# A change to a kernel

A Trainium2 kernel in raw Bass. Each change is traced through the code before it is run; then its result is given, and at the end why.

## The inputs

From the reference program:

~~~python
D_MODEL = 2048
BATCH = 1
SEQ = 512
DEPTH = 1
DEC_BATCH = 1
DEC_SEQ = 256
PAST_LEN = 128
ATTN_HEADS = 16
ATTN_HEAD_DIM = 128
ATTN_WIDTH = ATTN_HEADS * ATTN_HEAD_DIM
DILATED_PATTERNS = ((128, 1), (512, 4), (2048, 16))
N_BUCKETS = 32
BUCKET_MAX_DIST = 1024
SSM_HEADS = 32
SSM_HEAD_DIM = 64
SSM_WIDTH = SSM_HEADS * SSM_HEAD_DIM
SSM_GROUPS = 4
SSM_HEADS_PER_GROUP = SSM_HEADS // SSM_GROUPS
SSM_STATE = 128
CONV_WIDTH = 5
CHUNK = 128
CONV_CH = SSM_WIDTH + 2 * SSM_GROUPS * SSM_STATE
MIX_WIDTH = ATTN_WIDTH + SSM_WIDTH
IN_COLS = 4 * ATTN_WIDTH + SSM_WIDTH + CONV_CH + 2 * SSM_HEADS
EPS = 1e-6
kernel_name = "hybrid_dilated_attn_ssd_encoder"
_drawn_inputs = setup_inputs
def setup_inputs(seed: int = 0) -> dict:
    key = jax.random.key(seed)
    ks = jax.random.split(key, 16)
    f32 = jnp.float32
    dt0 = jnp.exp(jax.random.uniform(ks[8], (DEPTH, SSM_HEADS), f32) * (math.log(0.1) - math.log(0.001))
                  + math.log(0.001))
    dt1 = jnp.exp(jax.random.uniform(ks[9], (DEPTH, SSM_HEADS), f32) * (math.log(0.1) - math.log(0.001))
                  + math.log(0.001))
    return {
        "x_prompt": jax.random.normal(ks[0], (BATCH, SEQ, D_MODEL), f32),
        "x_sample": jax.random.normal(ks[1], (DEC_BATCH, DEC_SEQ, D_MODEL), f32),
        "pre_norm_g": 1.0 + 0.1 * jax.random.normal(ks[2], (DEPTH, D_MODEL), f32),
        "w_in": jax.random.normal(ks[3], (DEPTH, D_MODEL, IN_COLS), f32) * D_MODEL ** -0.5,
        "rel_bias_table": 0.5 * jax.random.normal(ks[4], (N_BUCKETS, ATTN_HEADS), f32),
        "attn_norm_g": 1.0 + 0.1 * jax.random.normal(ks[5], (DEPTH, ATTN_WIDTH), f32),
        "conv_w": jax.random.normal(ks[6], (DEPTH, CONV_WIDTH, CONV_CH), f32) * CONV_WIDTH ** -0.5,
        "conv_b": 0.02 * jax.random.normal(ks[7], (DEPTH, CONV_CH), f32),
        "dt_bias_fwd": dt0 + jnp.log(-jnp.expm1(-dt0)),
        "dt_bias_bwd": dt1 + jnp.log(-jnp.expm1(-dt1)),
        "a_log_fwd": jnp.log(jax.random.uniform(ks[10], (DEPTH, SSM_HEADS), f32, 1.0, 16.0)),
        "a_log_bwd": jnp.log(jax.random.uniform(ks[11], (DEPTH, SSM_HEADS), f32, 1.0, 16.0)),
        "d_skip": 1.0 + 0.1 * jax.random.normal(ks[12], (DEPTH, SSM_HEADS), f32),
        "ssm_norm_g": 1.0 + 0.1 * jax.random.normal(ks[13], (DEPTH, SSM_WIDTH), f32),
        "w_out": jax.random.normal(ks[14], (DEPTH, MIX_WIDTH, D_MODEL), f32) * MIX_WIDTH ** -0.5,
        "post_norm_g": 1.0 + 0.1 * jax.random.normal(ks[15], (DEPTH, D_MODEL), f32),
    }
def setup_inputs(seed=0):
    import zlib
    import numpy as np
    out = dict(_drawn_inputs(seed))
    spreads = {}
    factors = {'conv_b': 2.956}
    for name, (base, spread) in spreads.items():
        noise = np.random.default_rng([zlib.crc32(name.encode()), seed]).standard_normal(out[name].shape)
        drawn = base * np.exp(spread * noise) if base else spread * noise
        out[name] = __import__('jax').numpy.asarray(drawn.astype(out[name].dtype))
    for name, factor in factors.items():
        out[name] = (out[name] * factor).astype(out[name].dtype)
    return out
~~~

## The kernel

This version passes the check below. Parts that the changes do not touch are left out, as marked.

~~~python
import math
from contextlib import ExitStack
import numpy as np
import concourse.bass as bass
from concourse import mybir
P = 128
D_MODEL = 2048
SEQ, DEC_SEQ = 512, 256
T = SEQ + DEC_SEQ
HEADS, HEAD_DIM = 16, 128
WINDOWS = ((128, 1), (512, 4), (2048, 16))
N_BUCKETS, BUCKET_MAX_DIST = 32, 1024
# ... lines 13 to 21 left out
HALF_T = T // 2
# ... lines 23 to 34 left out
ZX_V, ZX_ZA, ZX_ZS, ZX_XS, ZX_Q = 0, 16, 32, 48, 64
# ... lines 36 to 42 left out
PAIR_KINDS = {
    "vq": (P, (COL_V + WIN * P, COL_Q), ((ZX_V + WIN) * P, ZX_Q * P)),
    "v": (2 * P, tuple(COL_V + (WIN + n - 1) * P for n in range(2)), tuple((ZX_V + WIN + n - 1) * P for n in range(2))),
# ... lines 46 to 59 left out
SBUF_AT = 1152
# ... lines 61 to 104 left out
    rel = np.arange(BROW) - (SEQ - 1)
    count = sum(((rel % dil == 0) & (np.abs(rel) <= win // 2)).astype(np.int64) for win, dil in WINDOWS)
    hot = np.zeros((N_BUCKETS + 1, BROW), np.float32)
    hot[t5_bucket(rel), np.arange(BROW)] = 1.0
    hot[N_BUCKETS] = np.where(count > 0, np.log(np.maximum(count, 1)), NEG)
    return sq, hot
def encoder(nc, x_prompt, x_sample, pre_g, w_in, rel_table, attn_g, conv_w, conv_b, dtb_f, dtb_b,
            alog_f, alog_b, d_skip, ssm_g, w_out, post_g, squares, hots,
            zx_scr, y12_scr, t_scr, u_scr, brow_scr, strip_scr, loc_scr, er_scr, cb_scr, y_prompt, y_sample):
    f32, f32r = mybir.dt.float32, mybir.dt.float32r
    ALU, ACT, AX = mybir.AluOpType, mybir.ActivationFunctionType, mybir.AxisListType
    ds = bass.ds
    ctx = ExitStack()
    with ctx:
        place = [SBUF_AT]
        def sb(name, shape, dt=f32):
            n = 4
            for d in shape[1:]:
                n *= d
            place[0] += n
            return nc.alloc_sbuf_tensor_at(name, shape, dt, offset=place[0] - n)
        def sem(name):
            return ctx.enter_context(nc.semaphore(name))
        h_hi = sb("h_hi", [P, KT * T], f32r)
        h_lo_at = place[0]
        h_lo = sb("h_lo", [P, KT * T], f32r)
        h_lo_f = nc.alloc_sbuf_tensor_at("h_lo_f", [P, KT * T], f32, offset=h_lo_at)
        w_raw = sb("w_raw", [P, NCH, KC * P])
        w_hi = sb("w_hi", [P, NCH, KC * P], f32r)
        w_lo = sb("w_lo", [P, NCH, KC * P], f32r)
        qk_at = place[0]
        q_hi, q_lo, k_hi, k_lo = (sb(n, [P, T], f32r) for n in ("q_hi", "q_lo", "k_hi", "k_lo"))
        raw_qk = nc.alloc_sbuf_tensor_at("raw_qk", [P, 4 * T], f32, offset=qk_at)
# ... lines 138 to 143 stand in the diff
        skip_cols = sb("skip_cols", [P, SSM_TILES])
        loc_ssum = sb("loc_ssum", [P, 2 * TT * 64])
        loc_cols = loc_ssum[:, 0:TT * 64]
        coef = sb("coef", [P, PAIRS * 32])
        osq_sum = sb("osq_sum", [P, T])
        cur = sb("cur", [P, 128])
        tap_cur, bias_cur = cur[:, 0:5], cur[:, 5:6]
        mx, nmx, lsum, rinv = (cur[:, 84 + 6 * i:90 + 6 * i] for i in range(4))
        ssq, rx = cur[:, 108:114], cur[:, 114:120]
        stage_at = place[0]
        stage = sb("stage", [P, STAGE])
        T_LO, T_HI = (0, 3072, 7560), (10632, 16776, 13704)
        t_lo, t_hi = ([nc.alloc_sbuf_tensor_at(f"t{r + 1}_{n}", [P, HT], f32r, offset=stage_at + 4 * at)
                       for r, at in enumerate(ats)] for n, ats in (("lo", T_LO), ("hi", T_HI)))
        w_flat = w_raw[:, :, :].rearrange("p a b -> p (a b)")
        raw_a, raw_b, raw_c, raw_d, raw_e = (
            stage[:, 6144:6144 + HW], raw_qk[:, 0:HW], raw_qk[:, HW:2 * HW], raw_qk[:, 2 * HW:3 * HW],
            w_flat[:, 0:HW])
        c1_buf, c2_buf = w_flat[:, HW:HW + T], osq_sum[:, :]
        win_buf = (osq_sum[:, :], raw_qk[:, HW:HW + T])
        at = [0]
        def carve(n):
            at[0] += n
            assert at[0] <= STAGE
            return stage[:, at[0] - n:at[0]]
        XW = T + 8
        xs_raw = carve(XW)
        vT, v_tok, za, xsT, zs = (carve(T) for _ in range(5))
        strip = carve(STRIP)
        probs = carve(4 * SEQ)
        probs_s = carve(2 * DEC_SEQ)
        pT = carve(4 * SEQ)
        pT_s = carve(2 * DEC_SEQ)
        sqT = carve(XW)
        decay = carve(4 * T)
        er = carve(2 * T)
        x_tok = carve(T)
        cb = carve(PAIRS * P + 2 * T)
        conv = sqT
        xsc = pT[:, 0:PAIRS * P]
        part_at = lambda name, n, at: nc.alloc_sbuf_tensor_at(name, [P, n], f32r, offset=stage_at + 4 * at)
        v_lo, v_hi = part_at("v_lo", T, XW), part_at("v_hi", T, XW + T)
        PROBS_AT = XW + 5 * T + STRIP
# ... lines 187 to 192 stand in the diff
        s0 = (TT + 1) * D_MODEL
        par_a, par_b = stage[0:120, s0:s0 + P], stage[0:72, s0 + P:s0 + 2 * P]
        table = stage[0:33, s0 + 2 * P:s0 + 2 * P + 16]
        hot = stage[0:33, s0 + 512:s0 + 512 + BROW]
        brow = stage[0:16, s0 + 2048:s0 + 2048 + BROW]
        bc_raw = [decay[:, 0:XW], decay[:, XW:2 * XW]]
        bc_conv = [decay[:, 2 * XW:3 * XW], er[:, 0:XW]]
        X_TOK = at[0] - (PAIRS * P + 2 * T) - T
        BC_LO = (stage_at + 4 * 6144, stage_at + 4 * X_TOK)
        BC_HI = (qk_at, qk_at + 4 * 2 * HW)
        bcT = [stage[:, 6144:6144 + T], x_tok]
        bcT_lo, bcT_hi = ([nc.alloc_sbuf_tensor_at(f"bcT_{n}{q}", [P, T], f32r, offset=ats[q])
                           for q in range(2)] for n, ats in (("lo", BC_LO), ("hi", BC_HI)))
        BC_PASSES = ((bcT_hi[0], bcT_hi[1]), (bcT_hi[0], bcT_lo[1]), (bcT_lo[0], bcT_hi[1]))
        dtT = pT[0:64, 0:T]
        W6 = TT * 64
        dx, du, dz, dz2, dp = (pT[:, T:T + W6], pT[:, T + W6:T + 2 * W6], pT[:, T + 2 * W6:T + 3 * W6],
                               probs_s[:, 0:W6], pT_s[:, 0:W6])
        dt_nat, log_dt = du, dz
        by_head = lambda t: t.rearrange("p (q d h c) -> p d c q h", q=16, d=2, h=2, c=TT)
        by_chunk = lambda t: t.rearrange("p (c d q h) -> p d c q h", c=TT, d=2, q=16, h=2)
        coef4 = coef[:, :].rearrange("p (q r h) -> p r q h", q=16, r=PAIRS, h=2)
        dtb_row, a_row = sqT[:, 0:64], sqT[:, 64:128]
        skip_row = sqT[:, 128 + W6:128 + W6 + 32]
        loc_rows = x_tok[0:64, :]
        er_rows = xsT[0:64, 0:T]
        adt = sqT[:, 128:128 + W6]
        MG = GRP * T
        m_hi = [h_hi[:, i * MG:(i + 1) * MG] for i in range(2)]
        m_lo = [h_lo[:, i * MG:(i + 1) * MG] for i in range(2)]
# ... lines 223 to 238 left out
        s_tmp = nc.alloc_sbuf_tensor_at("s_tmp", [P, MG], f32, offset=SBUF_AT)
        s_sum = [s_tmp[:, i * AW:(i + 1) * AW].rearrange("p (k t) -> p k t", k=GRP) for i in range(2)]
        u_buf = (raw_qk[:, 0:MG], stage[:, TT * D_MODEL + 2 * WG:TT * D_MODEL + 2 * WG + MG], h_lo_f[:, 0:MG])
        U_OF = ((0, 1), (0, 2), (0, 1))
        u_tokens = lambda n, th: u_buf[n].rearrange("p (k t) -> p k t", k=GRP)[:, :, th * HALF_T:(th + 1) * HALF_T]
        w2_first = w_raw[:, :, :].rearrange("p a b -> p (a b)")
        w2_second = w2_first
        w2_first = stage[:, 0:WG]
        u_first = [raw_qk[:, k * T:(k + 1) * T] for k in range(GRP)]
        usq = w2_second[:, 0:T]
        diag_att = w2_second[:, T:2 * T]
        diag_ssm = (w2_second[:, 2 * T:2 * T + HALF_T], stage[:, TT * D_MODEL + 2 * WG + MG:TT * D_MODEL + 2 * WG + MG + HALF_T])
        r_att_row = osq_sum[:, :]
        usq_first = (strip[:, 0:T], zs)
        ssum = loc_ssum[:, :]
        g_row = w_raw[:, :, :].rearrange("p a b -> p (a b)")
        x_back = [stage[:, TT * D_MODEL + i * D_MODEL:TT * D_MODEL + (i + 1) * D_MODEL] for i in (2, 0, 1)]
        XB = len(x_back)
        fin_junk = loc_ssum[:, 0:NBW]
        r_cur = coef[:, 0:3 * TT].rearrange("p (a t) -> p a t", a=3)
        fin = coef[:, 3 * TT:(NB + 7) * TT].rearrange("p (a t) -> p a t", t=TT)
        fin_parts, fin_sum, fin_mean, fin_rms = fin[:, 0:NB + 1, :], fin[:, NB + 1, :], fin[:, NB + 2, :], fin[:, NB + 3, :]
        STAT_FIRST, STAT_ATT, STAT_SECOND, STAT_THIRD, STAT_LAST = range(5)
        r_of = lambda j: r_cur[:, min(j, 2), :]
        r_plain = lambda s: r_of(STAT_ATT if s else STAT_FIRST)
        ps = ctx.enter_context(nc.psum_tensor("ps", [P, 8, 512], f32))
        x_in = [sem(f"x_in{t}") for t in range(TT)]
        small_in, hot_in, brow_out = sem("small_in"), sem("hot_in"), sem("brow_out")
        strip_out = sem("strip_out")
        row_in = sem("row_in")
        x_squared, x_ms, x_root, x_rinv, x_scaled = (sem(n) for n in (
            "x_squared", "x_ms", "x_root", "x_rinv", "x_scaled"))
        cols_ready, cols_read, brow_ready, brow_read = (sem(n) for n in (
            "cols_ready", "cols_read", "brow_ready", "brow_read"))
        table_ones = sem("table_ones")
        w_zeroed = sem("w_zeroed")
        xt_done, h_hi_done, h_lo_done = sem("xt_done"), sem("h_hi_done"), sem("h_lo_done")
        w_in_s = [sem(f"w_in{c}") for c in range(NCH)]
        w_hi_done, w_lo_done, w_used = sem("w_hi_done"), sem("w_lo_done"), sem("w_used")
        raw_in = [sem(f"raw_in_{n}") for n in "abcd"]
        wsum_done, half_done, snap_done, comb_done, c21_done = (sem(n) for n in (
            "wsum_done", "half_done", "snap_done", "comb_done", "c21_done"))
        c1_out, c2_out, win_out = sem("c1_out"), sem("c2_out"), [sem(f"win_out{i}") for i in range(2)]
        y12_out, y12_in, y12_back = sem("y12_out"), sem("y12_in"), sem("y12_back")
        t_sum, t_hi_done, t_lo_done = sem("t_sum"), sem("t_hi_done"), sem("t_lo_done")
        v_in, xs_in, za_in, zs_in, z_silu = (sem(n) for n in ("v_in", "xs_in", "za_in", "zs_in", "z_silu"))
        qk_hi_done = sem("qk_hi_done")
        tile_done, tile_out = sem("tile_done"), sem("tile_out")
        q0_in, q0_out = sem("q0_in"), sem("q0_out")
        pads = sem("pads")
        bc_conved, bc_silu, bc_hi_done, bc_lo_done, pcb_ready, pcb_read, cb_stored = (sem(n) for n in (
            "bc_conved", "bc_silu", "bc_hi_done", "bc_lo_done", "pcb_ready", "pcb_read", "cb_stored"))
        dt_log, dt_out, dtt_ready, dt_exp_arg, dt_exp, a_exp, adt_ready = (sem(n) for n in (
            "dt_log", "dt_out", "dtt_ready", "dt_exp_arg", "dt_exp", "a_exp", "adt_ready"))
        cum_ready, loc_read, rows_read, coef_exp, coef_done = (sem(n) for n in (
            "cum_ready", "loc_read", "rows_read", "coef_exp", "coef_done"))
        rows_stored = sem("rows_stored")
        strip_in, decay_in, er_in, cb_in = sem("strip_in"), sem("decay_in"), sem("er_in"), sem("cb_in")
        scores_ready, sscores_ready, pt_ready, pts_ready, pv_ready, vt_ready = (sem(n) for n in (
            "scores_ready", "sscores_ready", "pt_ready", "pts_ready", "pv_ready", "vt_ready"))
        biased, negmax, probs_exp, normed, pt_out, pt_lo_done, pts_out, pts_lo_done, v_lo_done = (sem(n) for n in (
            "biased", "negmax", "probs_exp", "normed", "pt_out", "pt_lo_done", "pts_out", "pts_lo_done", "v_lo_done"))
        o_out, o_sq, att_gated, ua_stored, vt_out = (sem(n) for n in (
            "o_out", "o_sq", "att_gated", "ua_stored", "vt_out"))
        conved, xs_silu, xt_ready, xt_out, xsc_done, decay_arg, decay_exp, wmat_done = (sem(n) for n in (
            "conved", "xs_silu", "xt_ready", "xt_out", "xsc_done", "decay_arg", "decay_exp", "wmat_done"))
        off_ready, off_read, diag_ready, diag_read, y_gated, ys_stored = (sem(n) for n in (
            "off_ready", "off_read", "diag_ready", "diag_read", "y_gated", "ys_stored"))
        dve_seq = sem("dve_seq")
# ... lines 308 to 587 left out
        def _(pe):
            pe.wait_ge(small_in, 16 * 6)
            nc.tensor.transpose(ps[:, 7, 0:120], par_a, ident[0:120, 0:120])
            nc.tensor.transpose(ps[:, 7, 128:200], par_b, ident[0:72, 0:72]).then_inc(cols_ready, 1)
# ... lines 592 to 605 left out
            for half in range(2):
                for k in range(KT):
# ... lines 608 to 610 left out
                    for q in range(3):
# ... lines 612 to 614 left out
                        last = nc.tensor.transpose(ps[:, 2 + n % TURN, q * P:(q + 1) * P],
                                                   x_rows[t][:, k * P:(k + 1) * P], ident)
# ... lines 617 to 694 left out
            def dt_transposes():
                pe.wait_ge(dt_out, 1)
                pe.wait_ge(brow_read, 2)
                for c in range(TT):
                    last = nc.tensor.transpose(ps[:, 5, c * 64:(c + 1) * 64], dtT[:, c * P:(c + 1) * P],
                                               ident[0:64, 0:64])
# ... lines 701 to 727 left out
                last.then_inc(cum_ready, 1)
            biases_by_distance()
            bc_tiles(0, None)
            with pe.Fori(0, SSM_GROUPS - 1) as g:
                bc_tiles(g + 1, g)
            QK_PASSES = ((q_hi, k_hi), (q_hi, k_lo), (q_lo, k_hi))
            def slot(s, a, i):
                if a is not None and s == 0:
                    pe.wait_ge(tile_out, tile_of(a, K) + 1)
                    if isinstance(a, int) and a == 0:
                        pe.wait_ge(q0_out, 1)
                    pe.wait_ge(v_lo_done, 2 * a + 2)
                    if not isinstance(a, int) or a > 0:
                        pe.wait_ge(diag_read, a)
                    for t in range(PCH):
                        for n, (q, k) in enumerate(QK_PASSES):
                            last = nc.tensor.matmul(ps[:, 4 + t, :], q[:, t * P:(t + 1) * P], k[:, 0:SEQ],
                                                    start=(n == 0), stop=(n == 2))
                        last.then_inc(scores_ready, 1)
                if a is not None and s == 1:
                    pe.wait_ge(biased, 6 * a + 1)
                    for t in range(2):
                        for n, (q, k) in enumerate(QK_PASSES):
                            last = nc.tensor.matmul(ps[:, 4, t * DEC_SEQ:(t + 1) * DEC_SEQ],
                                                    q[:, SEQ + t * P:SEQ + (t + 1) * P], k[:, SEQ:T],
                                                    start=(n == 0), stop=(n == 2))
                    last.then_inc(sscores_ready, 1)
                if a is not None and s == 2:
                    pe.wait_ge(normed, 6 * a + 4)
# ... lines 757 to 764 stand in the diff
                    pe.wait_ge(pt_lo_done, 4 * a + 1)
                    for b in range(2):
                        for t in range(2):
                            o = b * DEC_SEQ
                            last = nc.tensor.transpose(
                                ps[:, 4, o + t * P:o + (t + 1) * P],
                                probs_s[:, t * DEC_SEQ + b * P:t * DEC_SEQ + (b + 1) * P], ident)
                    last.then_inc(pts_ready, 1)
                if a is not None and s == 3:
                    pe.wait_ge(pt_lo_done, 4 * a + 4)
                    for b in range(PCH):
                        for n, (v, p) in enumerate(((v_hi, pT_hi), (v_hi, pT_lo), (v_lo, pT_hi))):
                            last = nc.tensor.matmul(ps[:, 5, :], v[:, b * P:(b + 1) * P], p[:, b * SEQ:(b + 1) * SEQ],
                                                    start=(b == 0 and n == 0), stop=(b == PCH - 1 and n == 2))
                    last.then_inc(pv_ready, 1)
                if a is not None and s == 4:
                    pe.wait_ge(pts_lo_done, a + 1)
                    for b in range(2):
                        for n, (v, p) in enumerate(((v_hi, pTs_hi), (v_hi, pTs_lo), (v_lo, pTs_hi))):
                            last = nc.tensor.matmul(ps[:, 6, 0:DEC_SEQ], v[:, SEQ + b * P:SEQ + (b + 1) * P],
                                                    p[:, b * DEC_SEQ:(b + 1) * DEC_SEQ],
                                                    start=(b == 0 and n == 0), stop=(b == 1 and n == 2))
                    last.then_inc(pv_ready, 1)
                if a is not None and s == 4:
                    pe.wait_ge(xs_silu, a + 1)
                    for half, bank in ((0, 7), (1, 4)):
                        for q in range(3):
                            c = 3 * half + q
                            last = nc.tensor.transpose(ps[:, bank, q * P:(q + 1) * P],
                                                       xsT[:, c * P:(c + 1) * P], ident)
                        last.then_inc(xt_ready, 1)
                if a is not None and s == 6:
                    pe.wait_ge(o_out, 2 * a + 2)
                    pe.wait_ge(xsc_done, a + 1)
                    pe.wait_ge(cb_in, 16 * (a // 4) + 16)
                    if i is not None:
                        pe.wait_ge(v_lo_done, 2 * i + 2)
                    for sample in (False, True):
                        for d, lc, sc0, n, pair0 in RUNS:
                            if (lc >= PCH) != sample:
                                continue
                            b, o = (7, lc - PCH) if sample else ((6, lc) if d == 0 else (5, lc + 1))
                            for q in range(n):
                                pr = pair0 + q
                                last = nc.tensor.matmul(ps[:, b, o * P:(o + 1) * P], xsc[:, pr * P:(pr + 1) * P],
                                                        cb[:, pr * P:(pr + 1) * P], start=(q == 0),
                                                        stop=(q == n - 1))
                        last.then_inc(off_ready, 1)
                if a is not None and s == 7:
                    pe.wait_ge(off_read, 2 * a + 1)
                    pe.wait_ge(wmat_done, a + 1)
                    for c in range(TT):
                        b, o = (5, c) if c < PCH else (6, c - PCH)
                        for h in range(2):
                            last = nc.tensor.matmul(
                                ps[64 * h:64 * h + 64, b, o * P:(o + 1) * P],
                                x_tok[:, c * P + 64 * h:c * P + 64 * h + 64],
                                decay[:, h * T + c * P:h * T + (c + 1) * P], start=True, stop=True)
                        if c in (PCH - 1, TT - 1):
                            last.then_inc(diag_ready, 1)
                if i is not None and s == v_step(i):
                    pe.wait_ge(v_in, 16 * i + 16)
                    if a is not None:
                        pe.wait_ge(o_out, 2 * a + 2)
                    for half, bank in ((0, 5), (1, 6)):
                        for q in range(3):
                            c = 3 * half + q
                            last = nc.tensor.transpose(ps[:, bank, q * P:(q + 1) * P],
                                                       vT[:, c * P:(c + 1) * P], ident)
                        last.then_inc(vt_ready, 1)
            for s in range(2 * WIN):
                j, half = divmod(s, 2)
                gemm_half(win_chunk(NCH * j), PRO_TILES + j, (1 + j) % 2, half,
                          (lambda: cb_sample(SSM_GROUPS - 1)) if s == 3 else None)
                if s == 2:
                    cb_prompt(SSM_GROUPS - 1)
            def block_half(p, pp, n, bank, hh, hl, start, last):
                pe.wait_ge(w_lo_done, half_of(p, n) + 1)
                for kk in range(KC):
                    k = (n % 2) * KC + kk
                    w_h, w_l = (w[:, n_slot(n, pp), kk * P:(kk + 1) * P] for w in (w_hi, w_lo))
                    for q, (w, h) in enumerate(((w_h, hh), (w_h, hl), (w_l, hh))):
                        ins = nc.tensor.matmul(ps[:, bank, 0:HALF_T], w, h(k),
                                               start=(start and kk == 0 and q == 0), stop=(last and kk == KC - 1 and q == 2),
                                               skip_group_check=True)
                ins.then_inc(half_done, 1)
            def of_h(t, kh, th):
                return lambda k: t[:, (kh * HK + k) * T + th * HALF_T:(kh * HK + k) * T + (th + 1) * HALF_T]
            def of_t(t, r):
                return lambda k: t[r][:, k * HALF_T:(k + 1) * HALF_T]
            def block_product(p, pp, q, b, right, start, t_lo=()):
                hh, hl = right
                for half in range(2):
                    n = 2 * q + half
                    if t_lo:
                        pe.wait_ge(t_lo_done, t_lo[half])
                    block_half(p, pp, n, bank_of(pp, b), hh, hl, start and half == 0, half == 1)
            y11, y21, y22 = ((of_h(h_hi, *kt), of_h(h_lo, *kt)) for kt in ((0, 0), (1, 0), (1, 1)))
            t1, t3 = ((of_t(t_hi, r), of_t(t_lo, r)) for r in (0, 2))
            t2, t4 = (of_t(t_hi, 1), of_h(h_lo, 0, 1)), (of_h(h_hi, 0, 1), of_t(t_lo, 1))
            def pair(p, pp):
                first = isinstance(p, int) and p == 0
# ... lines 867 to 905 left out
            def part(par, slot, bank, t, at=0, n=NBW):
                for k in range(GRP):
                    for p, (m, w) in enumerate(((m_hi, w2_hi), (m_hi, w2_lo), (m_lo, w2_hi))):
                        last = nc.tensor.matmul(
                            ps[:, bank, 0:n], m[par][:, k * T + t * P:k * T + (t + 1) * P],
# ... lines 911 to 913 left out
            def sums_of_squares(j):
# ... lines 915 to 926 left out
                bank, at = (6, 0) if j == STAT_FIRST else (7, HALF_T)
                for t in range(TT):
                    last = nc.tensor.matmul(ps[:, bank, at + t:at + t + 1], src[:, t * P:(t + 1) * P], ones[:, 0:1],
# ... lines 930 to 953 left out
            def block_unit(step, p, i):
# ... lines 955 to 958 left out
                bank = i if chained else 6 + i % 2
# ... lines 960 to 973 left out
                for k in range(GRP):
# ... lines 975 to 981 left out
                    for q, (m, w) in enumerate(((m_h, w_h), (m_h, w_l), (m_l, w_h))):
                        last = nc.tensor.matmul(ps[:, bank, :], m, w, skip_group_check=True,
# ... lines 984 to 1036 left out
        def _(act):
# ... lines 1038 to 1183 left out
                    act.dma_start(er[64 * h:64 * h + 64, :].rearrange("p (d n) -> p d n", d=2)[:, :, P:T],
                                  er_scr.rearrange("(d h) t -> d (h t)", d=2)[:, (2 * a + h) * T + P:(2 * a + h + 1) * T]
                                  .partition_broadcast(64)).then_inc(er_in, 16)
                if a % 4 == 0:
                    act.dma_start(cb, cb_scr[a // 4 * P:(a // 4 + 1) * P, :]).then_inc(cb_in, 16)
            def load_strip(i):
                act.wait_ge(strip_out, 64 * (i // 2) + 64)
                act.dma_start(strip, strip_scr[i * P:(i + 1) * P, :]).then_inc(strip_in, 16)
            def load_zx(dst, base, i, done):
                act.dma_start(dst, zx_scr[(i + base) * P:(i + base + 1) * P, :]).then_inc(done, 16)
            def load_xs(i):
                row = (i + ZX_XS) * P
                act.dma_start(xs_raw[:, 2:2 + SEQ], zx_scr[row:row + P, 0:SEQ]).then_inc(xs_in, 16)
                act.dma_start(xs_raw[:, 6 + SEQ:6 + T], zx_scr[row:row + P, SEQ:T]).then_inc(xs_in, 16)
            def square_first(k):
                if k == 1:
                    act.wait_ge(u_first_in, 16)
                    act.wait_ge(biased, 6 * HEADS)
                    act.wait_ge(y_gated, HEADS - 1)
                if k == 3:
                    act.wait_ge(usq_added, 2)
                nc.scalar.activation(usq_first[(k + 1) % 2], u_first[k], ACT.Square).then_inc(usq_done, 1)
            def store_att(a):
                act.wait_ge(att_gated, a + 1)
                act.dma_start(u_scr[a * P:(a + 1) * P, :], oT).then_inc(ua_stored, 16)
            def store_y(a):
                act.wait_ge(y_gated, a + 1)
                act.dma_start(u_scr[(a + HEADS) * P:(a + HEADS + 1) * P, :], y).then_inc(ys_stored, 16)
            def step(s, a, i, ip=0):
                if a is None and s == 0:
                    act.wait_ge(pads, 3)
                    act.dma_start(raw_qk[:, T:2 * T], zx_scr[ZX_Q * P:(ZX_Q + 1) * P, :]).then_inc(q0_in, 16)
                    load_zx(vT, ZX_V, 0, v_in)
                    load_xs(0)
                    load_strip(0)
                    load_zx(za, ZX_ZA, 0, za_in)
                    load_zx(zs, ZX_ZS, 0, zs_in)
                    load_decays(0)
                if a is not None and s == 0:
                    act.wait_ge(negmax, 2 * a + 1)
                    for t in range(PCH):
                        nc.scalar.activation(probs[:, t * SEQ:(t + 1) * SEQ], probs[:, t * SEQ:(t + 1) * SEQ], ACT.Exp,
                                             bias=nmx[:, t:t + 1], accum_out=lsum[:, t:t + 1]).then_inc(probs_exp, 1)
                    if a > 0:
                        store_y(a - 1)
                        load_decays(a)
                        if i is not None:
                            load_zx(zs, ZX_ZS, a, zs_in)
                if a is not None and s == 1:
                    act.wait_ge(negmax, 2 * a + 2)
                    if i is not None:
                        load_strip(i)
                    for t in range(2):
                        nc.scalar.activation(probs_s[:, t * DEC_SEQ:(t + 1) * DEC_SEQ],
                                             probs_s[:, t * DEC_SEQ:(t + 1) * DEC_SEQ], ACT.Exp,
                                             bias=nmx[:, PCH + t:PCH + t + 1],
                                             accum_out=lsum[:, PCH + t:PCH + t + 1]).then_inc(probs_exp, 1)
                if a is not None and s == 2:
                    for b in range(PCH):
                        act.wait_ge(pt_ready, 4 * a + b + 1)
                        nc.scalar.activation(pT_hi[:, b * SEQ:(b + 1) * SEQ], ps[:, 4 + b, :], ACT.Copy
                                             ).then_inc(pt_out, 1)
                if a is None and s == 5:
                    act.wait_ge(q0_in, 16)
                    nc.scalar.activation(q_hi[:, :], raw_qk[:, T:2 * T], ACT.Copy, scale=Q_SCALE).then_inc(qk_hi_done, 1)
                if a is not None and i is not None and s == 3:
                    tile_ready(tile_of(i, Q))
                    act.wait_ge(sscores_ready, a + 1)
                    tile_hi(parity_of(ip, Q), q_hi, Q_SCALE)
                if a is not None and s == 3:
                    act.wait_ge(pts_ready, a + 1)
                    nc.scalar.activation(pTs_hi[:, :], ps[:, 4, :], ACT.Copy).then_inc(pts_out, 1)
                    if i is None:
                        square_first(1)
                        square_first(2)
                    silu_of_xs(a)
                    if i is not None:
                        load_xs(i)
                        silu_of_gates(a)
                    else:
                        tile_ready(tile_of(HEADS, 0))
                        tile_into(tile_of(HEADS, 0), parity_of(0, 0), za, ACT.Silu)
                    act.wait_ge(pv_ready, 2 * a + 1)
                    nc.scalar.activation(oT[:, 0:SEQ], ps[:, 5, :], ACT.Copy).then_inc(o_out, 1)
                    exp_of_decays(a)
                if a is not None and s == 4:
                    act.wait_ge(pv_ready, 2 * a + 2)
                    nc.scalar.activation(oT[:, SEQ:T], ps[:, 6, 0:DEC_SEQ], ACT.Copy).then_inc(o_out, 1)
                    if i is not None:
                        load_zx(vT, ZX_V, i, v_in)
                if a is not None and s == 4:
                    for half, bank in ((0, 7), (1, 4)):
                        act.wait_ge(xt_ready, 2 * a + half + 1)
                        nc.scalar.activation(x_tok[:, half * HALF_T:(half + 1) * HALF_T], ps[:, bank, 0:HALF_T],
                                             ACT.Copy).then_inc(xt_out, 1)
                    act.wait_ge(o_out, 2 * a + 2)
                    act.wait_ge(xs_silu, a + 1)
                    nc.scalar.activation(sqT[:, 0:T], oT, ACT.Square).then_inc(o_sq, 1)
                if i is not None and s == v_step(i):
                    for half, bank in ((0, 5), (1, 6)):
                        act.wait_ge(vt_ready, 2 * i + half + 1)
                        nc.scalar.activation(v_hi[:, half * HALF_T:(half + 1) * HALF_T], ps[:, bank, 0:HALF_T],
                                             ACT.Copy).then_inc(vt_out, 1)
                    if i + 2 < HEADS:
                        for part in range(2):
                            make_strips(i // 2 * 2 + 2, 2 * (i % 2) + part)
                if a is not None and s == 5:
                    store_att(a)
                    if i is not None and i + 1 < HEADS:
                        load_zx(za, ZX_ZA, i, za_in)
                if i is not None and s == 7:
                    tile_ready(tile_of(i, K))
                    tile_hi(parity_of(ip, K), k_hi, 1.0)
            def t_hi_of(n, dst, src):
                act.wait_ge(t_sum, n)
                nc.scalar.activation(dst, src, ACT.Copy).then_inc(t_hi_done, 1)
            def half_hi(p, pp, n):
                src = (raw_a, raw_e, raw_a, raw_c, raw_b, raw_c, raw_d)[n // 2][:, (n % 2) * KC * P:(n % 2 + 1) * KC * P]
                if n // 2 in (0, 3, 6):
                    act.wait_ge(raw_in[{0: 0, 3: 2, 6: 3}[n // 2]], 16 * p + 16)
                else:
                    act.wait_ge(wsum_done, 4 * p + {1: 1, 2: 3, 4: 2, 5: 4}[n // 2])
                if isinstance(p, int) and HP * p + n < NCH:
# ... lines 1307 to 1438 left out
            def diagonals(j, n, halves):
# ... lines 1440 to 1444 left out
                for t in range(TT):
                    at = t % (TT // 2) * P
                    last = nc.scalar.activation(halves[t // (TT // 2)][:, at:at + P], ident, ACT.Copy,
# ... lines 1448 to 1530 left out
        def _(dve):
# ... lines 1532 to 1537 left out
            def copy(dst, src):
                return nc.vector.tensor_copy(dst, src)
# ... lines 1540 to 1558 left out
            copy(conv_cols[:, :], ps[:, 7, 0:120]).then_inc(cols_read, 1)
            copy(vec_cols[:, :], ps[:, 7, 128:200]).then_inc(cols_read, 1)
# ... lines 1561 to 1575 left out
            def biases_out():
                for n in range(2):
                    dve.wait_ge(brow_ready, n + 1)
                    copy(brow[:, n * 512:(n + 1) * 512], ps[0:16, 4 + n, :]).then_inc(brow_read, 1)
# ... lines 1580 to 1597 left out
            def bc_conv_step(g):
                taps = conv_cols[:, :].rearrange("p (k t) -> p k t", k=CONV_W)
                for q in range(2):
                    tile = 2 * g + q
                    ct = 16 + 4 * q + g
                    did(copy(tap_cur, taps[:, :, ds(ct, 1)].rearrange("p k t -> p (k t)")))
                    did(copy(bias_cur, convb_cols[:, ds(ct, 1)]))
# ... lines 1605 to 1613 left out
            def cb_out(g, sample):
                own = cb[:, PAIRS * P:].rearrange("p (d c n) -> p d c n", d=2, c=TT)
                for bank in ((4,) if sample else (4, 5, 6, 7)):
                    dve.wait_ge(pcb_ready, 5 * g + (5 if sample else bank - 3))
                    srcs = (PCH, PCH + 1) if sample else (bank - 4,)
                    for sc in srcs:
                        base = (sc - PCH) * DEC_SEQ if sample else 0
                        first = PCH if sample else 0
                        for d in range(2):
                            o = base + (sc - first) * P
                            last = nc.vector.tensor_tensor(own[:, d, sc, :], ps[:, bank, o:o + P], tri_incl[d],
                                                           ALU.mult)
                        for d, lc, sc0, n, pair0 in RUNS:
                            if sc0 <= sc < sc0 + n:
                                pr, o = pair0 + sc - sc0, base + (lc - first) * P
                                last = copy(cb[:, pr * P:(pr + 1) * P], ps[:, bank, o:o + P])
# ... lines 1630 to 1663 left out
            def locs_and_coefs():
# ... lines 1665 to 1673 left out
                for h in range(2):
                    part = slice(64 * h, 64 * h + 64)
                    did(copy(skip_cols[part, :], skip_row[part, :].rearrange("p (t h) -> p h t", h=2)[:, h, :]))
# ... lines 1677 to 1768 left out
            def step(s, a, i, ip=0):
# ... lines 1770 to 1783 left out
                if i is not None and s == v_step(i):
                    for half, bank in ((0, 5), (1, 6)):
                        part = slice(half * HALF_T, (half + 1) * HALF_T)
                        dve.wait_ge(vt_out, 2 * i + half + 1)
                        nc.vector.tensor_tensor(v_lo[:, part], ps[:, bank, 0:HALF_T], v_hi[:, part].bitcast(f32), ALU.subtract
# ... lines 1789 to 1791 left out
                if s == 0:
# ... lines 1793 to 1795 left out
                    for t in range(PCH):
                        o = SEQ - P - t * P
                        dve.wait_ge(scores_ready, PCH * a + t + 1)
                        nc.vector.tensor_tensor_reduce(
                            out=probs[:, t * SEQ:(t + 1) * SEQ], in0=ps[:, 4 + t, :], in1=strip[:, o:o + SEQ],
# ... lines 1801 to 1805 left out
                if s == 1:
# ... lines 1807 to 1809 left out
                    for t in range(PCH):
                        nc.vector.tensor_scalar(probs[:, t * SEQ:(t + 1) * SEQ], probs[:, t * SEQ:(t + 1) * SEQ],
# ... lines 1812 to 1964 left out
                        halves(12)
                halves(13)
            def pair(p, pp):
                for n in range(HP):
                    if n == 2:
                        wsum_e(p)
                        wsum_b(p)
                    if n == 3:
                        wsum_a(p)
                    if n == 8:
                        wsum_c(p)
                    half_lo(p, pp, n)
                    if n == 0:
                        combine(p - 1, 1 - pp, 2, 12, 3, c1_buf[:, HALF_T:T])
                    if n == 10:
                        combine(p, pp, 1, 8, 1, c1_buf[:, 0:HALF_T])
                    if n == 12:
                        combine(p, pp, 0, 10, 2, c2_buf[:, HALF_T:T])
            first_pair()
            pair(1, 1)
            with dve.Fori(1, NP // 2) as g:
                pair(2 * g, 0)
                pair(2 * g + 1, 1)
            split_lo(chunk_of(0, NCH + 0), 0)
            combine(NP - 1, LAST_PP, 2, 12, 3, c1_buf[:, HALF_T:T])
            split_lo(chunk_of(0, NCH + 1), 1)
            dve.wait_ge(half_done, HTOT)
            dve.wait_ge(y12_in, 32)
            copy(h_block(h_lo, 0, 1), stage[:, T_LO[0]:T_LO[0] + HT].rearrange("p (k t) -> p k t", t=HALF_T)
                 ).then_inc(y12_back, 1)
            split_lo(chunk_of(0, NCH + 2), 2)
            split_lo(chunk_of(0, NCH + 3), 3)
            dve.wait_ge(y12_back, 2)
            nc.vector.memset(xs_raw[:, 0:2], 0.0)
            nc.vector.memset(xs_raw[:, 2 + SEQ:6 + SEQ], 0.0)
            nc.vector.memset(xs_raw[:, 6 + T:8 + T], 0.0).then_inc(pads, 1)
            dve.wait_ge(c2_out, 16 * NP)
            did(nc.vector.memset(osq_sum[:, :], 0.0))
            def iteration(i, ip, a):
                for s in range(NCH if a is None else 0, IT_CHUNKS):
                    m = s + NCH
                    if s <= 1:
                        step(s, a, i, ip)
                    split_lo(chunk_of(i, m), m % NCH)
                    if s > 1:
                        step(s, a, i, ip)
            iteration(0, 0, None)
            for i in range(1, HEADS):
                iteration(i, i % 2, i - 1)
            def w2_split(u):
                dve.wait_ge(w2_hi_done, u)
                nc.vector.tensor_tensor(w2_lo[w2_slot(u)], w2_raw[u % 2] if u >= 2 else w2_second,
                                        w2_hi[w2_slot(u)].bitcast(f32),
                                        ALU.subtract).then_inc(w2_lo_done, 1)
            def split_first_parts(k):
                dve.wait_ge(w2_piece_hi, k + 1)
                nc.vector.tensor_tensor(w2_lo[0][:, k * NBW:(k + 1) * NBW], w2_first[:, k * NBW:(k + 1) * NBW],
                                        w2_hi[0][:, k * NBW:(k + 1) * NBW].bitcast(f32), ALU.subtract
                                        ).then_inc(w2_piece_lo, 1)
                dve.wait_ge(m_hi_done, k + 1)
                kt = STEP_GROUPS[0] * GRP + k
                nc.vector.scalar_tensor_tensor(
                    m_lo[0][:, k * T:(k + 1) * T], u_first[k], mix_cols[:, kt:kt + 1],
                    m_hi[0][:, k * T:(k + 1) * T].bitcast(f32), ALU.mult, ALU.subtract).then_inc(m_lo_done, 1)
# ... lines 2029 to 2061 left out
            def mean_and_root(j):
# ... lines 2063 to 2065 left out
                bank, at = (6, 0) if j == STAT_FIRST else (7, HALF_T)
                nc.vector.tensor_scalar(r_of(j), ps[:, bank, at:at + TT], 1.0 / (D_MODEL if j == STAT_ATT else GRP * P), EPS,
# ... lines 2068 to 2108 left out
            def add_unit(step, p, i):
                n = (step * PHASES + p) * PHASE_UNITS + i
                nbp, t = divmod(i, TT // 2)
                bank = i if p % 2 == 0 else 6 + i % 2
# ... lines 2113 to 2117 left out
                for th, nh, turned in PHASE_OUT[p]:
                    o = (t + th * (TT // 2)) * D_MODEL + nh * HALF_N + nbp * NBW
                    ins = nc.vector.tensor_tensor(acc[:, o:o + NBW], acc[:, o:o + NBW], ps[:, bank, :],
# ... lines 2121 to 2252 left out
~~~

## The check

Each version is built for the chip and then run in the instruction-level simulator with its race detector on. The run must end, and the outputs must be finite and agree with the reference within bounds. A version can fail by a data race, a semaphore race, a deadlock, NaN or inf, wrong values, a read of memory that it has not written, or a refusal by the build. The simulator fills memory that was never written with NaN and refuses most reads of bytes that still belong to an earlier tile.

## Change 1, to the kernel above

~~~diff
--- before.py
+++ after.py
@@ -138,6 +138,7 @@
         sq_c = sb("sq_c", [P, 6 * P])
         ident, tri_f, tri_b, stri_f, stri_b, ones = (sq_c[:, i * P:(i + 1) * P] for i in range(6))
         tri_incl, tri_strict = (tri_f, tri_b), (stri_f, stri_b)
+        ident_r = nc.alloc_sbuf_tensor_at("ident_r", [P, P], f32r, offset=place[0] - 4 * 6 * P)
         conv_cols = sb("conv_cols", [P, CONV_W * 24])
         vec_cols = sb("vec_cols", [P, 72])
         convb_cols, pre_cols, mix_cols = vec_cols[:, 0:24], vec_cols[:, 24:40], vec_cols[:, 40:72]
@@ -187,6 +188,7 @@
         pT_lo, pTs_lo = part_at("pT_lo", 4 * SEQ, PROBS_AT), part_at("pTs_lo", 2 * DEC_SEQ, PROBS_AT + 4 * SEQ)
         PT_AT = PROBS_AT + 4 * SEQ + 2 * DEC_SEQ
         pT_hi, pTs_hi = part_at("pT_hi", 4 * SEQ, PT_AT), part_at("pTs_hi", 2 * DEC_SEQ, PT_AT + 4 * SEQ)
+        probs_r = part_at("probs_r", 4 * SEQ, PROBS_AT)
         oT, ytmp, ytmp_s, y = probs[:, 0:T], probs[:, T:2 * T], probs[:, 2 * T:2 * T + DEC_SEQ], xsT
         x_rows = [stage[:, t * D_MODEL:(t + 1) * D_MODEL] for t in range(TT)]
         x_junk = stage[:, TT * D_MODEL:(TT + 1) * D_MODEL]
@@ -757,8 +759,8 @@
                     pe.wait_ge(biased, 6 * a + 6)
                     for b in range(PCH):
                         for t in range(PCH):
-                            last = nc.tensor.transpose(ps[:, 4 + b, t * P:(t + 1) * P],
-                                                       probs[:, t * SEQ + b * P:t * SEQ + (b + 1) * P], ident)
+                            last = nc.tensor.transpose(ps[:, 4 + b, t * P:(t + 1) * P].bitcast(f32r),
+                                                       probs_r[:, t * SEQ + b * P:t * SEQ + (b + 1) * P], ident_r[:, :])
                         last.then_inc(pt_ready, 1)
                 if a is not None and s == 3:
                     pe.wait_ge(normed, 6 * a + 6)
~~~

### Trace

1. The hunks.
 - Hunk 1 adds `ident_r`, a [128,128] f32r tensor at `place[0] - 4 * 6 * P`.
 - Hunk 2 adds `probs_r`, 4*SEQ f32r elements at float index `PROBS_AT` of `stage`.
 - Hunk 3 changes the 16 prompt-probability transposes at s == 2. Input is `probs_r`, identity is `ident_r[:, :]`, and output is banks 4 to 7 bitcast to f32r. Waits and `pt_ready` stay.

2. Does `ident_r` cover the identity? `sb("sq_c", [P, 6 * P])` adds 4*768 = 3072 bytes to `place[0]`. The new line comes before `conv_cols`, so `place[0] - 3072` is the first byte of `sq_c`. `ident` is the i = 0 slice, floats 0 to 127, or 512 bytes; `ident_r` is 512 bytes per partition. The bytes match, and `place[0]` does not move, so later tensors keep their addresses.

3. Does `probs_r` cover `probs`? The carve order is `xs_raw` (XW), five tiles of T, `strip` (STRIP), then `probs`. XW = 776, so `probs` starts at 776 + 3840 + STRIP = `PROBS_AT`. `part_at` uses `stage_at + 4 * at`. Length is 2048 floats in both. There is no offset error and no added space.

4. Who writes these bytes first? `sq_c` is loaded in omitted lines, but the first printed PE transposes already use `ident` after `small_in` reaches 96, and PE reads it there. The new read at s == 2 is much later on the same queue. `probs` is written by DVE `tensor_tensor_reduce`, by ACT Exp in place, and by the DVE `tensor_scalar`, all through the f32 name. Both aliases are only other names for written bytes, so no NaN fill is exposed.

5. Order for a = 0: PE waits for `normed` >= 4 and `biased` >= 6. The four prompt normalisations raise `normed` to 4. For a = 7 the values are 46 and 48, for a = 15 they are 94 and 96. Reads are the same bytes at the same point as before: the b = 3, t = 3 slice is 1920 to 2047, inside 2048. Nothing is moved ahead of its wait.

6. Does overwriting `probs` by `pT_lo` become exposed? Both start at `PROBS_AT`. The DVE waits for that subtraction are left out. `pt_ready` still rises once per b on the last of four transposes, giving 4a + 4 after the final read. Matmuls complete in program order, so an instruction waiting on those counts has the same guarantee. A shorter PE time cannot weaken a semaphore wait.

7. PSUM: each transpose writes 128 words of bank 4 + b; four of them fill 512 words, exactly one bank. ACT waits for `4 * a + b + 1` before reading bank 4 + b, and PE is then on another bank. The f32r bitcast keeps 4-byte elements, so the f32 readers see the same addresses. The later scores, PV and x transposes keep their waits.

8. Is the dtype combination legal? The Trainium skill's PSUM page says transposes write the input dtype uncast. Input, identity and output are all f32r, so the output bitcast suits that rule. Operands lie in SBUF, output in PSUM, and the 128x128 shape fits. One question stays: these f32r operands were produced by instructions writing f32, whereas the printed f32r matmul operands such as `pT_hi`, `v_lo` and `q_hi` are written under f32r names. The Trainium skill does not say whether a build check demands a rounded producer, nor whether it applies to a transpose. This is a residual H risk.

9. Does the value change? If the transpose moves words untouched, PSUM holds the full f32 probability, and `pT_hi` plus the low part are as before. If f32r reading rounded them, the low part would shrink to zero and the three-pass PV product would lose its correction in the prompt part only. The identity's 0 and 1 are exact either way. The uncast transpose statement supports the first reading, though it speaks of the output dtype rather than of f32r input bits. A residual F risk remains, limited by probabilities being at most 1.

10. The sample transposes at s == 3 still use `probs_s` and `ident`, both f32, with an f32 PSUM view. PE alternates dtype between instructions, which the kernel already does between f32r matmuls and f32 transposes. No mixed pair occurs inside one instruction.

11. Weighing: addresses, counts, banks and waits all close. The riskiest access is the f32r read of `probs_r` over f32-written bytes. Its timing closes with `pe.wait_ge(normed, 6 * a + 4)`, and its values with the uncast transpose. A build refusal for unrounded f32r is the leading alternative, and rounding past the bounds comes next. The forecast is a pass with moderate confidence.

Verdict before the run: it passes the check (chance of passing: 66 in 100).

### Result

The version read memory that it had not written, or went out of bounds.

~~~text
RuntimeError: Attempt to read data for sbuf tensor ident_r_61 (id: 18) accessed memory that's potentially conflicting with
  - sq_c_60 (line 125, 
~~~

## Trying a fix

The message, cut after `sq_c_60 (line 125, `, refuses a read through `ident_r_61` (id 18) because its bytes belong to `sq_c_60`; line 125 is attached to `sq_c_60`. Hunk 1 sets the fault off: it allocates `ident_r` over `ident`, and nothing writes under that name. The changed transposes then read it, while the data was written as `sq_c` (likely by a left-out load). Correct addresses and waits do not move ownership between tensors. `probs_r`, too, is not written under its own name: `tensor_tensor_reduce`, Exp and `tensor_scalar` write `stage` through `probs`; the message names only `ident_r`. One repair is to give the transposes f32r operands that remain views of the written tensors. The kernel does this in `v_hi[:, part].bitcast(f32)`. Copying into owned f32r tensors would add space and risk rounding, so both reads become bitcasts and both allocations go.

~~~diff
--- before.py
+++ after.py
@@ -139,5 +139,4 @@
         ident, tri_f, tri_b, stri_f, stri_b, ones = (sq_c[:, i * P:(i + 1) * P] for i in range(6))
         tri_incl, tri_strict = (tri_f, tri_b), (stri_f, stri_b)
-        ident_r = nc.alloc_sbuf_tensor_at("ident_r", [P, P], f32r, offset=place[0] - 4 * 6 * P)
         conv_cols = sb("conv_cols", [P, CONV_W * 24])
         vec_cols = sb("vec_cols", [P, 72])
@@ -189,5 +188,4 @@
         PT_AT = PROBS_AT + 4 * SEQ + 2 * DEC_SEQ
         pT_hi, pTs_hi = part_at("pT_hi", 4 * SEQ, PT_AT), part_at("pTs_hi", 2 * DEC_SEQ, PT_AT + 4 * SEQ)
-        probs_r = part_at("probs_r", 4 * SEQ, PROBS_AT)
         oT, ytmp, ytmp_s, y = probs[:, 0:T], probs[:, T:2 * T], probs[:, 2 * T:2 * T + DEC_SEQ], xsT
         x_rows = [stage[:, t * D_MODEL:(t + 1) * D_MODEL] for t in range(TT)]
@@ -761,5 +759,6 @@
                         for t in range(PCH):
                             last = nc.tensor.transpose(ps[:, 4 + b, t * P:(t + 1) * P].bitcast(f32r),
-                                                       probs_r[:, t * SEQ + b * P:t * SEQ + (b + 1) * P], ident_r[:, :])
+                                                       probs[:, t * SEQ + b * P:t * SEQ + (b + 1) * P].bitcast(f32r),
+                                                       ident.bitcast(f32r))
                         last.then_inc(pt_ready, 1)
                 if a is not None and s == 3:
~~~

The bitcasts keep the tensors `sq_c` and `stage`, under which the bytes were written, so neither read meets a foreign owner. Slices, waits, `pt_ready` counts and space stay as before, and all three transpose types remain f32r. The first fault may hide two others: a demand for an f32r-writing producer, now visible under the same tensor name, or rounding of the probabilities before `pT_lo` is formed. The uncast transpose makes a pass somewhat more likely. Chance of passing: 71 in 100.

The patched version was refused by the build.

~~~text
DOES NOT COMPILE: [INTERNAL_ERROR] [NCC_INLA001] Unhandled exception with message: === BIR verification failed ===
Reason: Instruction output is consumed by FP32r matmult I-4106 but is not rounded to FP32r
Instruction: I-1147
Opcode: DMACopy
Instruction Source: (DMACopy: I-1147)Source Kernel "kernel:"File "kernel.py",line 390
Output index: 0
Argument AP:
Access Pattern: [[768,128],[1,768]]
Offset: 0
Memory Location: {sq_c_60}@SB<0,136320>(128x3072)#Internal DebugInfo: <sq_c_60||[128, 768]>
~~~

### A second try, on top of the first

The ownership refusal is not what now appears; the build refusal does, so the first patch fell short. FP32r matmult I-4106 consumes the output of DMACopy I-1147, at line 390, which writes `sq_c_60` as [[768,128],[1,768]] without rounding to FP32r. Hunk 3 makes the transposes f32r consumers. `probs` has the same want: the last write to it is the f32 normalisation. A repair can supply producers that write f32r tensors. The identity gets a DVE copy, and `tensor_scalar` writes `probs_r` in place. `sq_c` at 136320, with the later allocations and a STRIP of likely 896, leaves too little room for 512 bytes. `load_decays` fills `er` only from column P, so the first P columns likely stay free and hold `ident_r`.

~~~diff
--- before.py
+++ after.py
@@ -188,4 +188,6 @@
         PT_AT = PROBS_AT + 4 * SEQ + 2 * DEC_SEQ
         pT_hi, pTs_hi = part_at("pT_hi", 4 * SEQ, PT_AT), part_at("pTs_hi", 2 * DEC_SEQ, PT_AT + 4 * SEQ)
+        probs_r = part_at("probs_r", 4 * SEQ, PROBS_AT)
+        ident_r = part_at("ident_r", P, PT_AT + 4 * SEQ + 2 * DEC_SEQ + XW + 4 * T)
         oT, ytmp, ytmp_s, y = probs[:, 0:T], probs[:, T:2 * T], probs[:, 2 * T:2 * T + DEC_SEQ], xsT
         x_rows = [stage[:, t * D_MODEL:(t + 1) * D_MODEL] for t in range(TT)]
@@ -759,6 +761,5 @@
                         for t in range(PCH):
                             last = nc.tensor.transpose(ps[:, 4 + b, t * P:(t + 1) * P].bitcast(f32r),
-                                                       probs[:, t * SEQ + b * P:t * SEQ + (b + 1) * P].bitcast(f32r),
-                                                       ident.bitcast(f32r))
+                                                       probs_r[:, t * SEQ + b * P:t * SEQ + (b + 1) * P], ident_r[:, :])
                         last.then_inc(pt_ready, 1)
                 if a is not None and s == 3:
@@ -1810,5 +1811,5 @@
                     settle()
                     for t in range(PCH):
-                        nc.vector.tensor_scalar(probs[:, t * SEQ:(t + 1) * SEQ], probs[:, t * SEQ:(t + 1) * SEQ],
+                        nc.vector.tensor_scalar(probs_r[:, t * SEQ:(t + 1) * SEQ], probs[:, t * SEQ:(t + 1) * SEQ],
                                                 rinv[:, t:t + 1], None, ALU.mult).then_inc(normed, 1)
                     dve.wait_ge(sscores_ready, a + 1)
@@ -2001,4 +2002,5 @@
             nc.vector.memset(xs_raw[:, 6 + T:8 + T], 0.0).then_inc(pads, 1)
             dve.wait_ge(c2_out, 16 * NP)
+            did(copy(ident_r[:, :], ident))
             did(nc.vector.memset(osq_sum[:, :], 0.0))
             def iteration(i, ip, a):
~~~

Both operands are now written under f32r names, so neither the ownership rule nor the FP32r rule should object. The copy follows `half_done` at HTOT and precedes every `normed` count that PE awaits. Space is unchanged. The main risk is precision: rounding the normalised probabilities leaves `pT_lo` almost empty and may exceed the bounds. A left-out use of the first columns of `er` is the other risk. Together they weigh against a confident pass. Chance of passing: 42 in 100.

The patched version passed the check.

The run confirms that both refusals are gone and that the outputs stay within bounds; the patched version was not run on a chip. It cures the fault. If f32r writes round, it gives up the `pT_lo` correction of the prompt PV product; the pass with `v_lo` stays. The free columns of `er` and the space total rested on guesses at left-out lines. The first try's "would add space" is false: `ident_r` and `probs_r` overlay `stage`. The printed code shows no further place to mend.

## Why change 1 failed

Two rules decide, the first for change 1 and the second for the first try. The check text refuses most reads of bytes that still belong to an earlier tile, so a new name, such as `ident_r` here, usually needs a write of its own first. The second rule, from the build, is that an f32r transpose may not read, under the same tensor name, the output of an instruction such as DMACopy I-1147 that is not rounded to f32r. Before the change neither was broken here: the transposes read `probs` and `ident` as f32, under the names that had been written. A `bitcast` on the reading side keeps the tensor but leaves its producer writing f32. The last patch meets both rules at once, since `copy(ident_r[:, :], ident)` and the normalisation write f32r tensors before PE reads them.

For the ownership refusal only the checker objects: the code places the first `ident_r` at the identity's own address, so a chip would find the identity there. How silicon treats full f32 probabilities read as f32r is not run.

The trace in hindsight. Step 4 went wrong: "Both aliases are only other names for written bytes, so no NaN fill is exposed." It tested only for unwritten bytes, while the check text names another test, a read of bytes that still belong to an earlier tile. Step 11 carried the miss on: ownership of the aliased bytes was never weighed.

The printed code showed the contrast. `pT_hi` and `q_hi` are written by activations under those names before matmuls read them, and DVE reaches another dtype with `v_hi[:, part].bitcast(f32)`, a view of the same tensor.

Step 8's open question about a rounded producer is answered by the first try: under the same tensor name the build does demand one, and for a transpose too. Step 11 had ranked that refusal first among its alternatives, but still forecast a pass. On step 9's question, the patched version writes the probabilities to `probs_r` as f32r and stays within the bounds. Step 9 also overstated the loss: with `pT_lo` at zero the product would still have its `v_lo` pass, so only the correction for the probabilities would go. The sums in steps 2, 3 and 5 recount correctly.

To carry over. When a change reads existing bytes through a new `alloc_sbuf_tensor_at` name, find an instruction that writes them through that same name before the first read; for most reads, equal addresses and correct waits do not satisfy this checker. A `bitcast` of the written tensor keeps the name, but where the reader is an f32r matmul or transpose, the build can still refuse a producer that does not write f32r, as it did the DMACopy here.
